# A change to a kernel

A Trainium2 kernel in raw Bass. Each change is traced through the code before it is run; then its result is given, and at the end why.

## The inputs

From the reference program:

~~~python
D_MODEL = 1024
BATCH = 1
SEQ = 128
DEPTH = 2
DEC_BATCH = 1
DEC_SEQ = 256
PAST_LEN = 128
GRID_W = 64
N_MOD = 9
FFN_HIDDEN = 2816
NORM_EPS = 1e-6
GLA_HEADS = 6
GLA_DK = 32
GLA_DV = 64
GLA_QK = GLA_HEADS * GLA_DK
GLA_WIDTH = GLA_HEADS * GLA_DV
GLA_RANK = 16
GLA_TAU = 16.0
GLA_CHUNK = 64
GLA_COLS = 2 * GLA_QK + 2 * GLA_WIDTH + 2 * GLA_RANK
HY_WIDTH = 256
HY_BANDS = 16
HY_EMB = 1 + 2 * HY_BANDS
HY_HIDDEN = 64
HY_CONV_W = 3
HY_TARGET = 1e-2
HY_FAST = 0.3
HY_SLOW = 1.5
HY_COLS = 3 * HY_WIDTH
RW_HEADS = 6
RW_N = 64
RW_WIDTH = RW_HEADS * RW_N
RW_DECAY_RANK = 32
RW_AAA_RANK = 32
RW_GATE_RANK = 64
RW_LN_EPS = 64e-5
RW_COLS = 3 * RW_WIDTH + 2 * RW_DECAY_RANK + RW_AAA_RANK + RW_GATE_RANK
MIX_WIDTH = GLA_WIDTH + HY_WIDTH + RW_WIDTH
IN_COLS = GLA_COLS + HY_COLS + RW_COLS
kernel_name = 'hymba_gla_hyena_rwkv7_flow_backbone_step'
~~~

## The kernel

This version passes the check below. Parts that the changes do not touch are left out, as marked.

~~~python
import math
from contextlib import ExitStack
import numpy as np
import concourse.bass as bass
from concourse import mybir
D_MODEL, DEPTH, N_MOD, FFN = 1024, 2, 9, 2816
CTX, LAT, GRID_W = 128, 256, 64
TOK = CTX + LAT
KT = D_MODEL // 128
C = 64
NCH = TOK // C
PADT = TOK + 4
# ... lines 13 to 32 left out
PAD_AT = (1, CTX + 3)
# ... lines 34 to 55 left out
class Steps:
    def __init__(self, names):
        self.names = names.split()
        self.at = 0
        assert len(set(self.names)) == len(self.names)
    def __getitem__(self, name):
        return self.names.index(name) + 1
    def step(self, name):
        assert self.names[self.at] == name, (self.names[self.at], name)
        self.at += 1
        return 1
def build(nc, x_in, cond, ada_w, ada_b, w1_in, w1_out, mix_in, mix_out, w2_in, w2_out, gains, final_gain, chan, lowrank_a,
# ... lines 68 to 73 left out
    def sb(scope, name, shape, dt=F32):
        names[0] += 1
        return scope.enter_context(nc.sbuf_tensor(f"{name}_{names[0]}", shape, dt))
    with stack:
# ... lines 78 to 92 left out
        PS = stack.enter_context(nc.psum_tensor("ps", [128, 8 * 512], F32))
        SEMS = [stack.enter_context(nc.semaphore(f"s{i}")) for i in range(24)]
        sem_range = range(min(s.num for s in SEMS), max(s.num for s in SEMS) + 1)
        assert len(sem_range) == len(SEMS)
        def cst(name, lo=0, hi=None, p0=0, p1=128):
            a, b = CONST[name]
            return CST[p0:p1, a + lo:(b if hi is None else a + hi)]
        def bank(b, n=512, p0=0, p1=128):
            return PS[p0:p1, b * 512:b * 512 + n]
        def chn(name, k=0, p0=0, p1=128):
            return CHN[p0:p1, CH[name] + k:CH[name] + k + 1]
        def mm(out, lhsT, rhs, start=True, stop=True):
            return nc.tensor.matmul(out, lhsT, rhs, start=start, stop=stop)
# ... lines 106 to 115 left out
        load_done, cond_done = SEMS[:2]
        with ExitStack() as scope, nc.Block() as block:
            CND = sb(scope, "cond", [128, KT, 2])
            @block.sync
            def _(sp):
                sp.dma_start(CND[:, :, :], cond).then_inc(cond_done, 16)
                sp.dma_start(X[:, :, :], x_in).then_inc(load_done, 16)
                sp.dma_start(CST[:, :], const).then_inc(load_done, 16)
                sp.dma_start(ADB[:, :], ada_b).then_inc(load_done, 16)
                sp.wait_ge(load_done, 48)
            @block.scalar
            def _(act):
                act.wait_ge(cond_done, 16)
                nc.scalar.activation(SCN[:, :, :], CND[:, :, :], ACT.Silu)
            @block.vector
            def _(dve):
                nc.vector.memset(EPS[:, 0:1], NORM_EPS)
                nc.vector.memset(EPS[:, 1:2], RW_LN_EPS)
        zero_semaphores()
        class Ada:
# ... lines 136 to 145 left out
            def products(self, pe, n):
                for i in range(self.at, min(self.at + n, self.groups * KT)):
                    g, kt, u = i // KT, i % KT, i // (KT // 2)
                    b = kt % (KT // 2)
                    if b == 0:
                        pe.wait_ge(self.raw_full[u % self.slots], 16 * (u // self.slots + 1))
                    last = mm(bank(self.banks[g], ADA_W, 0, 2), SCN[:, kt, :], self.RAW[:, u % self.slots, b * ADA_W:(b + 1) * ADA_W],
                              kt == 0, kt == KT - 1)
                    if b == KT // 2 - 1:
                        last.then_inc(self.used, 1)
                self.at = min(self.at + n, self.groups * KT)
            def row(self, act, g):
                act.wait_ge(self.used, 2 * g + 2)
                nc.scalar.activation(self.ROW[:, g, :], bank(self.banks[g], ADA_W, 0, 2), ACT.Copy).then_inc(self.row_done, 1)
# ... lines 160 to 172 left out
        def ada_stage(k, groups):
            with ExitStack() as scope, nc.Block() as block:
                ADA = Ada(scope, SEMS[0:9], 6, [g % 7 for g in range(groups)])
                @block.sync
                def _(sp):
                    ADA.load(sp, k * groups)
                @block.tensor
                def _(pe):
                    ADA.products(pe, groups * KT)
                    ADA.turn(pe, 7)
                @block.scalar
                def _(act):
                    for g in range(groups):
                        ADA.row(act, g)
                @block.vector
                def _(dve):
                    ADA.add_bias(dve, 7, k * groups, k * (groups * ADA_T) + 3 * KT)
# ... lines 190 to 200 left out
        def derived_parameters(dve, done):
# ... lines 202 to 204 left out
            nc.vector.tensor_scalar(DRV[:, 22:25], CHN[:, CH["k_a"]:CH["k_a"] + 3], -1.0, 1.0, ALU.mult, ALU.add).then_inc(done, 1)
        class Stream:
# ... lines 207 to 212 left out
            def load(self, sp, j, s, k, src, cols):
                if type(k) is not int or j + s * k >= 2:
                    sp.wait_ge(self.rest_ready, k * s + (j - 1))
                sp.dma_start(self.RAW[:, j % 2, 0:cols], src).then_inc(self.raw_full[j % 2], 16)
# ... lines 217 to 241 left out
        class Norm:
# ... lines 243 to 260 left out
            def heads(self, act):
                for dt in range(KT):
                    act.wait_ge(self.xn_done, 3 + dt)
                    nc.scalar.activation(HHI[:, dt, :], self.SQ[:, dt, :], ACT.Copy).then_inc(self.head_done, 1)
# ... lines 265 to 305 left out
                def _(sp):
                    if which == 0:
                        layer_parameters(sp, lay, par_done)
                    for u in range(g1):
                        W.load(sp, u, 2, 0, rows(w_mixo, lay * N_MIXO + u), 2048)
                    def in_pair(k, last):
                        for j in range(2):
                            W.load(sp, g1 + j, 2, k, rows(w_in, lay * N_IN + k * 2 + j), IN_COLS)
                    def out_quad(k, last):
                        for j in range(4):
                            W.load(sp, g2 + j, 4, k, rows(w_out, lay * N_OUT + k * 4 + j), OUT_COLS)
                    peeled(sp, N_IN // 2, in_pair)
                    peeled(sp, N_OUT // 4, out_quad)
# ... lines 319 to 425 left out
        def mix_in_stage(lay, P, PR):
            pb_done, pad_done = SEMS[11:13]
            with ExitStack() as scope, nc.Block() as block:
# ... lines 429 to 431 left out
                def _(sp):
                    W.load(sp, 0, 2, 0, rows(mix_in, lay * N_MIX), 2048)
                    W.load(sp, 1, 2, 0, rows(mix_in, lay * N_MIX + 1), 2048)
                    with sp.Fori(1, N_MIX // 2) as k:
                        for j in range(2):
                            W.load(sp, j, 2, k, rows(mix_in, lay * N_MIX + k * 2 + j), 2048)
                    W.load(sp, N_MIX - 1, 2, 0, rows(mix_in, lay * N_MIX + (N_MIX - 1)), 2048)
# ... lines 439 to 449 left out
                def _(act):
# ... lines 451 to 454 left out
                    def body(j, k, permuted):
# ... lines 456 to 458 left out
                        for t in range(2):
                            ps = bank(2 * j + t, TOK)
                            tile = k * 4 + (2 * j + t - (N_PLAIN if permuted else 0))
                            row = (PR if permuted else P)[:, ds(tile, 1), :].rearrange("p o t -> p (o t)")
                            nc.scalar.activation(row[:, PAD_AT[0]:PAD_AT[0] + CTX], ps[:, 0:CTX], ACT.Copy)
                            dst, src = row[:, PAD_AT[1]:PAD_AT[1] + LAT], ps[:, CTX:TOK]
                            if permuted:
                                dst = dst.rearrange("p (c r) -> p c r", r=LAT // GRID_W)
                                src = src.rearrange("p (r c) -> p c r", c=GRID_W)
# ... lines 468 to 471 left out
                def _(dve):
                    W.split_rest(dve, 0, 2, 0, 2048)
                    for at in (0, CTX + 1, CTX + 2, PADT - 1):
                        nc.vector.memset(P[:, :, at:at + 1], 0.0)
                        last = nc.vector.memset(PR[:, :, at:at + 1], 0.0)
                    last.then_inc(pad_done, 1)
                    N.normalise(dve)
                    def body(j, k, permuted):
                        if not (type(k) is int and k == N_MIX // 2):
                            W.split_rest(dve, j + 1, 2, k, 2048)
                    units(dve, body)
                @block.tensor
                def _(pe):
                    N.sums(pe)
                    def body(j, k, permuted):
                        pe.wait_ge(W.rest_ready, k * 2 + (j + 1))
                        if not (type(k) is int and k == 0):
                            pe.wait_ge(pb_done, k * 2 + (j - 1))
                        for t in range(2):
                            for kt in range(KT):
                                if type(k) is int and k == 0 and j == 0 and t == 0:
                                    pe.wait_ge(N.rest_done, kt + 1)
                                last = three_pass(bank(2 * j + t, TOK), *W.block(j, t * KT + kt), HHI[:, kt, :], HLO[:, kt, :],
                                                  kt == 0, kt == KT - 1)
                        last.then_inc(W.used, 1)
                    units(pe, body)
            zero_semaphores()
        CHUNKS = [(PAD_AT[0] - 1 if c < 2 else PAD_AT[1] - 1 - CTX) + C * c for c in range(NCH)]
        W386 = PADT - 2
# ... lines 501 to 503 left out
        def hyena_stage(lay, P):
            load_done, pe_done, act_done, dve_done = SEMS[0:4]
# ... lines 506 to 510 left out
            with ExitStack() as scope, nc.Block() as block:
# ... lines 512 to 521 left out
                PR = sb(scope, "products", [128, 4, SB])
# ... lines 523 to 528 left out
                def _(sp):
                    sp.dma_start(HC[:, :], hconst).then_inc(load_done, 16)
                    sp.dma_start(HW[:, :], rows(hy_w, lay)).then_inc(load_done, 16)
                @block.tensor
                def _(pe):
                    pe.wait_ge(load_done, 32)
# ... lines 535 to 575 left out
                def _(act):
# ... lines 577 to 588 left out
                    nc.scalar.activation(HHI[:, 3:5, :], OT[:, :, :], ACT.Copy).then_inc(act_done, AC.step("head"))
                @block.vector
                def _(dve):
                    for i in range(6):
                        row = P[:, T_HY + i, :]
# ... lines 594 to 609 left out
                    for i in (1, 2):
                        u = H[:, i - 1, :]
                        dve.wait_ge(pe_done, PE[f"h{i}"])
                        nc.vector.tensor_scalar(u, bank(i - 1, TOK, 0, HY_HID), chn("hy_b", i - 1, 0, HY_HID),
                                                chn("hy_f", i - 1, 0, HY_HID), ALU.add, ALU.mult).then_inc(dve_done, DV.step(f"a{i}"))
# ... lines 615 to 658 left out
        def shift_mix(dve, row, n, i, s, t, out, done, steps, name):
            nc.vector.tensor_tensor(s, row[:, 0:W386], row[:, 2:2 + W386], ALU.add)
            nc.vector.tensor_scalar(t, row[:, 1:1 + W386], DRV[0:n, ds(i, 1)], None, ALU.mult).then_inc(done, steps.step(name + "_s"))
            dve.wait_ge(done, steps[name + "_s"])
            for (a, b), ss, tt in zip(SEGS, seg2(s), seg2(t)):
                last = nc.vector.scalar_tensor_tensor(out[:, a:b], ss, DRV[0:n, ds(i + 11, 1)], tt, ALU.mult, ALU.add)
            last.then_inc(done, steps.step(name))
        def gla_stage(lay, P, PR, TG, AL):
            load_done, pe_done, act_done, dve_done = SEMS[0:4]
# ... lines 668 to 674 left out
            with ExitStack() as scope, nc.Block() as block:
                K1 = sb(scope, "k_tile1", [64, W386])
                XB = sb(scope, "decay_in", [128, 4, W386])
                EX = sb(scope, "exp", [128, 4, W386])
                CU = sb(scope, "cum", [128, 4, W386])
                EP = sb(scope, "exp_cum", [128, 4, W386])
                EN = sb(scope, "exp_minus_cum", [128, 4, W386])
# ... lines 682 to 691 left out
                SH = sb(scope, "shift_sum", [128, W386])
                SHT = sb(scope, "shift_own", [128, W386])
                QD, KD, O, SQ = XB, EX, EP[:, 0:3, 0:TOK], EN[:, 0:3, 0:TOK]
                OT = CU[:, 0:3, 0:TOK]
                @block.sync
                def _(sp):
                    for z, c in ((0, 2), (1, NCH - 1)):
                        sp.dma_start(SS[:, :, z, c, :], gla_s0[ds(lay, 1), :, z, :, :].rearrange("o p t v -> (o p) t v"))\
                            .then_inc(load_done, 16)
                    sp.wait_ge(dve_done, DV["s1"])
                    sp.dma_start(gla_out0[ds(lay, 1), :, :, :].rearrange("o p z v -> (o p) z v"), FIN[:, 0, :, :]).then_inc(load_done, 16)
                    sp.dma_start(gla_out1[ds(lay, 1), :, :, :].rearrange("o p z v -> (o p) z v"), FIN[0:64, 1, :, :]).then_inc(load_done, 16)
                    sp.wait_ge(load_done, 64)
                @block.tensor
                def _(pe):
# ... lines 707 to 715 left out
                    last.then_inc(pe_done, PE.step("vt"))
# ... lines 717 to 724 left out
                    for z in range(2):
                        for c in range(NCH):
                            e, tt = c % 2, c // 2
# ... lines 728 to 764 left out
                def _(act):
                    nc.scalar.activation(SG[:, :, :], P[:, T_G:T_G + 3, 1:1 + W386], ACT.Silu).then_inc(act_done, AC.step("silu"))
# ... lines 767 to 778 left out
                    act.wait_ge(pe_done, PE["vt"])
                    nc.scalar.activation(VT[:, :, :], PS[:, 4 * 512:7 * 512].rearrange("p (t c) -> p t c", t=3)[:, :, 0:GLA_W], ACT.Copy)\
                        .then_inc(act_done, AC.step("vt"))
# ... lines 782 to 792 left out
                    nc.scalar.activation(SQ, O, ACT.Square).then_inc(act_done, AC.step("sq"))
# ... lines 794 to 797 left out
                    nc.scalar.activation(HHI[:, 0:3, :], OT, ACT.Copy).then_inc(act_done, AC.step("head"))
                @block.vector
                def _(dve):
                    nc.vector.tensor_copy(K1[:, :], P[64:128, T_QK1, 1:1 + W386]).then_inc(dve_done, DV.step("k1"))
# ... lines 802 to 833 left out
                    last.then_inc(dve_done, DV.step("zero"))
                    dve.wait_ge(dve_done, DV["zero"])
                    dve.wait_ge(pe_done, PE["upd"])
                    dve.wait_ge(load_done, 32)
# ... lines 838 to 869 left out
                    shift_mix(dve, XALR[:, :], 32, 10, SH[0:32, :], SHT[0:32, :], AL[:, :], dve_done, DV, "al")
                    dve.wait_ge(act_done, AC["o"])
                    for t in range(2):
                        dve.wait_ge(pe_done, PE[f"inter{t}"])
                        for h in ((0, 1, 2, 3), (4, 5))[t]:
                            p = slice(64 * (h % 2), 64 * (h % 2) + 64)
                            last = nc.vector.tensor_tensor(O[p, h // 2, :], bank(4 + h % 4, TOK, p.start, p.stop), O[p, h // 2, :], ALU.add)
# ... lines 877 to 880 left out
                    nc.vector.tensor_tensor(SN[:, :, :], SN[:, :, :], O, ALU.mult).then_inc(dve_done, DV.step("on"))
                    dve.wait_ge(dve_done, DV["on"])
                    for a, b, at in ((0, CTX, 0), (CTX, TOK, CTX + 2)):
                        last = nc.vector.scalar_tensor_tensor(OT[:, :, a:b], SN[:, :, a:b], chn("gla_norm"), SG[:, :, at:at + b - a],
                                                              ALU.mult, ALU.mult)
                    last.then_inc(dve_done, DV.step("out"))
                    dve.wait_ge(act_done, AC["head"])
# ... lines 888 to 916 stand in the diff
                G2 = sb(scope, "g", [128, TOK])
                SIG = sb(scope, "sig_w", [128, 2, TOK])
                CUM = sb(scope, "cum", [128, 2, TOK])
                E1 = sb(scope, "decay_incl", [128, 2, TOK])
                E2 = sb(scope, "decay_inv", [128, 2, TOK])
                E3 = sb(scope, "decay_excl", [128, 2, TOK])
                AR = sb(scope, "ar", [128, 2, NCH, 2, C])
# ... lines 924 to 944 stand in the diff
                    return [(z, s, ((t, 1 - t), (2 + t, 5 - t))[s][z]) for z in Z2 for s in Z2 if t < 2 or s == 1]
                def pchn(name, k=0):
                    return CHN[:, ds(pr + (CH[name] + k), 1)]
                PROBS = [(c, e) for c in range(NCH) for e in Z2]
                @block.sync
                def _(sp):
                    sp.dma_start(ST[:, 0, 1:4:2, :], rw_s0[ds(lay * NP + pr, 1), :, :, :].rearrange("o p z v -> (o p) z v"))\
                        .then_inc(load_done, 16)
                    ADA.load(sp, ada_first)
                    sp.wait_ge(dve_done, DV["st1"])
                    sp.dma_start(rw_out[ds(lay * NP + pr, 1), :, :, :].rearrange("o p z v -> (o p) z v"), FIN[:, :, :])\
                        .then_inc(load_done, 16)
                    sp.wait_ge(load_done, 32)
                @block.tensor
                def _(pe):
                    pe.wait_ge(act_done, AC["w2"])
# ... lines 961 to 968 left out
                    last.then_inc(pe_done, PE.step("vt"))
                    ADA.products(pe, 3)
                    pe.wait_ge(dve_done, DV["kx2"])
                    mm(bank(4, TOK), cst("heads"), KX2[:, :]).then_inc(pe_done, PE.step("kk"))
                    ADA.products(pe, 3)
                    pe.wait_ge(dve_done, DV["rk"])
                    mm(bank(5, TOK), cst("heads"), RK[:, :]).then_inc(pe_done, PE.step("bonus"))
                    ADA.products(pe, 10)
                    for z in Z2:
                        pe.wait_ge(dve_done, DV[f"ab{z}"])
                        if z == 0:
                            pe.wait_ge(act_done, AC["kstd"])
                            pe.wait_ge(ADA.row_done, 2)
                        else:
                            pe.wait_ge(dve_done, DV["q0"])
                            pe.wait_ge(act_done, AC["bt0"])
                        for c, e in PROBS:
                            a, r = (BK[half(e), z, c, :, :].rearrange("p x t -> p (x t)"), AR[half(e), z, c, :, :].rearrange("p x t -> p (x t)"))
                            mm(PS[:, e * 1024 + c * 128:e * 1024 + c * 128 + 128], a, r)
                            mm(bank(6, TOK, 64 * e, 64 * e + 64)[:, c * C:c * C + C], AR[half(e), z, c, 0, :], BK[half(e), z, c, 0, :])
                            mm(bank(7, TOK, 64 * e, 64 * e + 64)[:, c * C:c * C + C], BK[half(e), z, c, 0, :], AR[half(e), z, c, 0, :])
# ... lines 990 to 1040 stand in the diff
                        pe.wait_ge(ADA.row_done, 4)
                    pe.wait_ge(act_done, AC["vt"])
                    for t in range(4):
                        pe.wait_ge(dve_done, DV[f"st{t - 1}" if t else "s9_1"])
                        if t == 0:
                            pe.wait_ge(load_done, 16)
                        now = chunks(t)
                        for z, s, c in now:
                            m = 2 * z + s
                            for e in Z2:
                                out = PS[half(e), m * 64:m * 64 + 64]
                                mm(out, AR[half(e), z, c, 0, :], ST[half(e), t % 2, m, :], True, False)
                                last = mm(out, MR[:, z, c, e, 0:C], UV[:, z, c, e, :], False, True)
                        last.then_inc(pe_done, PE.step(f"x{t}"))
                        ADA.products(pe, 1)
                        pe.wait_ge(dve_done, DV[f"x{t}"])
                        for z, s, c in now:
                            m = 2 * z + s
                            for e in Z2:
                                last = mm(bank(1 + e, 256, 0, 64)[:, m * 64:m * 64 + 64], Y[half(e), z, c, :], XS[half(e), m, :])
# ... lines 1061 to 1063 left out
                        if t < 3:
                            for z, s, c in now:
                                m = 2 * z + s
                                for e in Z2:
                                    last = mm(PS[half(e), 2560 + m * 64:2560 + m * 64 + 64], BT[:, z, c, e, :], UV[:, z, c, e, :])
                            last.then_inc(pe_done, PE.step(f"s{t}"))
                            ADA.products(pe, 1)
                        for z, s, c in now:
                            m = 2 * z + s
                            for e in Z2:
                                out = bank(3 + z, TOK, 64 * e, 64 * e + 64)[:, c * C:c * C + C]
                                mm(out, UV[:, z, c, e, :], MR[:, z, c, e, C:2 * C], True, False)
                                last = mm(out, ST[half(e), t % 2, m, :], AR[half(e), z, c, 1, :], False, True)
                        last.then_inc(pe_done, PE.step(f"o{t}"))
                        ADA.products(pe, 1)
                    ADA.products(pe, 48)
                    pe.wait_ge(dve_done, DV["o"])
                    mm(bank(0, TOK), cst("heads"), O[:, :]).then_inc(pe_done, PE.step("mu"))
# ... lines 1082 to 1087 stand in the diff
                    act.wait_ge(pe_done, PE["low"])
                    for z in Z2:
                        last = nc.scalar.activation(SIG[:, z, :], bank(z, TOK), ACT.Sigmoid, bias=pchn("w0", 3 * z))
                    last.then_inc(act_done, AC.step("sigw"))
                    nc.scalar.activation(AA[:, :], bank(2, TOK), ACT.Sigmoid, bias=pchn("a0")).then_inc(act_done, AC.step("siga"))
                    act.wait_ge(dve_done, DV["cum"])
                    nc.scalar.activation(E1[:, :, :], CUM[:, :, :], ACT.Exp, scale=-DECAY).then_inc(act_done, AC.step("e1"))
                    nc.scalar.activation(E2[:, :, :], CUM[:, :, :], ACT.Exp, scale=DECAY).then_inc(act_done, AC.step("e2"))
                    act.wait_ge(dve_done, DV["cx"])
                    nc.scalar.activation(E3[:, :, :], CX[:, :, :], ACT.Exp, scale=-DECAY).then_inc(act_done, AC.step("e3"))
                    nc.scalar.activation(G2[:, :], bank(3, TOK), ACT.Copy).then_inc(act_done, AC.step("g"))
                    act.wait_ge(pe_done, PE["vt"])
                    for z in Z2:
                        last = nc.scalar.activation(UV[64:128, z, :, :, :].rearrange("p c e v -> p (c e v)"), PS[64:128, 3072:3072 + 768], ACT.Copy)
                    last.then_inc(act_done, AC.step("vt"))
                    act.wait_ge(pe_done, PE["kk"])
                    act.wait_ge(dve_done, DV["kfloor"])
                    nc.scalar.activation(RS[:, :], RS[:, :], ACT.Sqrt).then_inc(act_done, AC.step("kstd"))
                    ADA.row(act, 0)
                    ADA.row(act, 1)
                    for z in Z2:
                        act.wait_ge(pe_done, PE[f"gram{z}"])
# ... lines 1110 to 1123 stand in the diff
                    act.wait_ge(pe_done, PE["o3"])
                    nc.scalar.activation(RS[:, :], bank(4, TOK), ACT.Copy).then_inc(act_done, AC.step("ob"))
                    if groups > 2:
                        ADA.row(act, groups - 1)
                    act.wait_ge(dve_done, DV["oc"])
                    nc.scalar.activation(RK[:, :], OC[:, :], ACT.Square).then_inc(act_done, AC.step("sq"))
                    act.wait_ge(pe_done, PE["var"])
                    nc.scalar.activation(RS[:, :], bank(1, TOK), ACT.Sqrt, scale=1.0 / RW_N, bias=cst_lneps).then_inc(act_done, AC.step("std"))
                    act.wait_ge(dve_done, DV["out"])
                    nc.scalar.activation(HHI[:, ds(pr + 5, 1), :].rearrange("p o t -> p (o t)"), OTU[:, :], ACT.Copy)\
                        .then_inc(act_done, AC.step("head"))
                @block.vector
                def _(dve):
                    def wait_own(name):
                        dve.wait_ge(dve_done, DV[name])
                    def tt(out, a, b, op, name):
                        return nc.vector.tensor_tensor(out, a, b, op).then_inc(dve_done, DV.step(name))
                    nc.vector.tensor_copy(A2[:, :], LRA[0:32, ds(pr * 128 + GLA_QK, 128)]).then_inc(dve_done, DV.step("a2"))
                    for i, name in enumerate("rkv"):
# ... lines 1143 to 1149 stand in the diff
                    tt(KX2[:, :], KX[:, :], KX[:, :], ALU.mult, "kx2")
                    dve.wait_ge(pe_done, PE["kk"])
                    nc.vector.tensor_scalar(RS[:, :], bank(4, TOK), 1e-24, None, ALU.max).then_inc(dve_done, DV.step("kfloor"))
                    dve.wait_ge(act_done, AC["siga"])
                    nc.vector.tensor_scalar(KM[:, :], AA[:, :], pchn("k_a"), DRV[:, ds(pr + 22, 1)], ALU.mult, ALU.add)\
                        .then_inc(dve_done, DV.step("kt"))
                    wait_own("kt")
                    tt(KM[:, :], k, KM[:, :], ALU.mult, "km")
                    wait_own("km")
                    nc.vector.scalar_tensor_tensor(RK[:, :], r, pchn("r_k"), KM[:, :], ALU.mult, ALU.mult).then_inc(dve_done, DV.step("rk"))
                    dve.wait_ge(act_done, AC["sigw"])
                    nc.vector.tensor_tensor_scan(CUM[:, 0, :], cst("scan", 0, TOK), SIG[:, 0, :], 0.0, ALU.mult, ALU.add)
                    nc.vector.tensor_tensor_scan(CUM[:, 1, ::-1], cst("scan", TOK, 2 * TOK)[:, ::-1], SIG[:, 1, ::-1], 0.0, ALU.mult, ALU.add)\
                        .then_inc(dve_done, DV.step("cum"))
                    wait_own("cum")
                    tt(CX[:, :, :], CUM[:, :, :], SIG[:, :, :], ALU.subtract, "cx")
                    dve.wait_ge(pe_done, PE["bonus"])
                    tt(BON[:, :], bank(5, TOK), v, ALU.mult, "bon")
                    dve.wait_ge(act_done, AC["kstd"])
                    nc.vector.reciprocal(RS[:, :], RS[:, :]).then_inc(dve_done, DV.step("kinv"))
                    wait_own("kinv")
                    tt(KK[:, :], KX[:, :], RS[:, :], ALU.mult, "kk")
                    wait_own("kk")
                    nc.vector.scalar_tensor_tensor(BN[:, :], KK[:, :], -1.0, AA[:, :], ALU.mult, ALU.mult).then_inc(dve_done, DV.step("bn"))
                    wait_own("bn")
                    dve.wait_ge(act_done, AC["e3"])
                    def ch(ap):
                        return ap.rearrange("p (c t) -> p c t", t=C)
                    for z in Z2:
                        nc.vector.tensor_tensor(AR[:, z, :, 0, :], ch(KK[:, :]), ch(E3[:, z, :]), ALU.mult)
                        nc.vector.tensor_tensor(AR[:, z, :, 1, :], ch(r), ch(E1[:, z, :]), ALU.mult)
                        nc.vector.tensor_tensor(BK[:, z, :, 0, :], ch(BN[:, :]), ch(E2[:, z, :]), ALU.mult)
# ... lines 1182 to 1209 stand in the diff
                            tt(Y[:, z, :, :], XQ[:, z, :, 1, :], ch(bank(4 * z + 2, TOK)), ALU.add, f"s{i}_{z}")
                    for t in range(4):
                        now = chunks(t)
                        ms = slice(0, 4) if t < 2 else slice(1, 4, 2)
                        dve.wait_ge(pe_done, PE[f"x{t}"])
                        nc.vector.tensor_copy(XS[:, ms, :], bank(0, 256).rearrange("p (m v) -> p m v", v=64)[:, ms, :])\
                            .then_inc(dve_done, DV.step(f"x{t}"))
                        dve.wait_ge(pe_done, PE[f"u{t}"])
                        for z, s, c in now:
                            a = (2 * z + s) * 64
                            last = nc.vector.tensor_copy(UV[0:64, z, c, :, :], PS[0:64, 512:1536].rearrange("p (e x) -> p e x", e=2)[:, :, a:a + 64])
# ... lines 1221 to 1224 left out
                        if t == 0:
                            dve.wait_ge(load_done, 16)
                        tt(TMP[:, ms, :], bank(5, 256).rearrange("p (m v) -> p m v", v=64)[:, ms, :], ST[:, t % 2, ms, :], ALU.add, f"t{t}")
# ... lines 1228 to 1239 left out
                    nc.vector.scalar_tensor_tensor(OC[:, :], bank(0, TOK), -1.0 / RW_N, O[:, :], ALU.mult, ALU.add).then_inc(dve_done, DV.step("oc"))
# ... lines 1241 to 1245 left out
                    nc.vector.tensor_scalar(OC[:, :], OC[:, :], pchn("ln_w"), pchn("ln_b"), ALU.mult, ALU.add).then_inc(dve_done, DV.step("ln"))
# ... lines 1247 to 1261 left out
        def layer(lay, groups):
            ffn_stage(lay, 0, w1_in, w1_out, None)
            with ExitStack() as mixer:
                TG = sb(mixer, "tanh_w_sig_g", [128, TOK])
                AL = sb(mixer, "a_low", [32, TOK])
                PR = sb(mixer, "p_rwkv", [128, N_TILES - N_PLAIN, PADT])
                with ExitStack() as plain:
                    P = sb(plain, "p", [128, N_PLAIN, PADT])
# ... lines 1270 to 1279 left out
        with ExitStack() as scope, nc.Block() as block:
            SQ = sb(scope, "square", [128, KT, TOK])
# ... lines 1282 to 1285 left out
            def _(sp):
                sp.dma_start(FG[:, :], final_gain).then_inc(gain_done, 16)
                sp.wait_ge(y_done, 2 + KT)
                sp.dma_start(y_out, SQ[:, :, :]).then_inc(out_done, 16)
                sp.wait_ge(out_done, 16)
            @block.scalar
            def _(act):
                for dt in range(KT):
                    nc.scalar.activation(SQ[:, dt, :], X[:, dt, :], ACT.Square).then_inc(sq_done, 1)
                act.wait_ge(sum_done, 1)
                nc.scalar.activation(STD[:, :], bank(7, TOK), ACT.Sqrt, scale=1.0 / D_MODEL, bias=cst_eps).then_inc(std_done, 1)
            @block.tensor
            def _(pe):
                for dt in range(KT):
                    pe.wait_ge(sq_done, dt + 1)
                    last = mm(bank(7, TOK), cst("ones"), SQ[:, dt, :], dt == 0, dt == KT - 1)
                last.then_inc(sum_done, 1)
            @block.vector
            def _(dve):
                dve.wait_ge(std_done, 1)
                nc.vector.reciprocal(RSTD[:, :], STD[:, :]).then_inc(y_done, 1)
                dve.wait_ge(y_done, 1)
                nc.vector.tensor_tensor(SQ[:, :, :], X[:, :, :], RSTD[:, :].unsqueeze(1).to_broadcast([128, KT, TOK]), ALU.mult)\
                    .then_inc(y_done, 1)
                dve.wait_ge(y_done, 2)
                dve.wait_ge(gain_done, 16)
                for dt in range(KT):
                    nc.vector.tensor_scalar(SQ[:, dt, :], SQ[:, dt, :], FG[:, dt:dt + 1], None, ALU.mult).then_inc(y_done, 1)
# ... lines 1314 to 1323 left out
    before = (t[:, None] < t[None, :], t[:, None] > t[None, :])
# ... lines 1325 to 1467 left out
~~~

## The check

Each version is built for the chip and then run in the instruction-level simulator with its race detector on. The run must end, and the outputs must be finite and agree with the reference within bounds. A version can fail by a data race, a semaphore race, a deadlock, NaN or inf, wrong values, a read of memory that it has not written, or a refusal by the build. The simulator fills memory that was never written with NaN and refuses most reads of bytes that still belong to an earlier tile.

## Change 1, to the kernel above

~~~diff
--- before.py
+++ after.py
@@ -888,29 +888,27 @@
                     nc.vector.tensor_tensor(HLO[:, 0:3, :], OT, HHI[:, 0:3, :].bitcast(F32), ALU.subtract).then_inc(dve_done, DV.step("rest"))
             zero_semaphores()
         def rwkv_stage(lay, pr, PR, TG, AL, groups):
-            load_done, pe_done, act_done, dve_done = SEMS[0:4]
+            load_done, pe_done, act_done, dve_done, pool_done = SEMS[0:5]
             Z2 = range(2)
             inv = [f"s{i}_{z}" for i in range(1, 10) for z in Z2]
             PE = Steps("low vt kk bonus gram0 gram1 " + " ".join(inv) + " " +
                        " ".join(f"x{t} u{t} s{t} o{t}" for t in range(3)) + " x3 u3 o3 mu var")
-            AC = Steps("w2 sigw siga e1 e2 e3 g vt kstd bt0 bt1 " + " ".join(f"s{i}_{z}" for i in (1, 2, 3, 5, 6) for z in Z2) +
+            AC = Steps("w2 sigw siga e1 e2 e3 g vt kstd bt0 bd0 bt1 bd1 " + " ".join(f"s{i}_{z}" for i in (1, 2, 3, 5, 6) for z in Z2) +
                        " ob sq std head")
             DV = Steps("a2 r_s r k_s k v_s v kx kx2 kfloor kt km rk cum cx bon kinv kk bn ab0 ab1 st_init "
-                       "mr0 d0 q0 mr1 d1 q1 " + " ".join(f"s{i}_{z}" for i in (1, 2, 3, 4, 7, 8, 9) for z in Z2) + " " +
+                       "d0 mr0 q0 d1 mr1 q1 " + " ".join(f"s{i}_{z}" for i in ("1", "2t", "2", "3") for z in Z2) +
+                       " s4b_0 s4b_1 s4_0 s4_1 " + " ".join(f"s{i}_{z}" for i in (6, 7, 8, 9) for z in Z2) + " " +
                        " ".join(f"x{t} u{t} t{t} st{t}" for t in range(3)) + " x3 u3 o oc rinv on ln bo out rest")
+            PL = Steps("zero et0 et1")
             DECAY = math.exp(-0.5)
             with ExitStack() as scope, nc.Block() as block:
                 W2 = sb(scope, "w2_g2", [128, 128])
                 A2 = sb(scope, "a2", [32, 128])
                 RKV = sb(scope, "rkv", [128, 3, TOK])
-                SH = sb(scope, "shift_sum", [128, W386])
-                SHT = sb(scope, "shift_own", [128, W386])
                 KX = sb(scope, "k_scaled", [128, TOK])
                 KX2 = sb(scope, "square", [128, TOK])
                 RS = sb(scope, "std", [128, TOK])
-                KK = sb(scope, "kk", [128, TOK])
                 AA = sb(scope, "a", [128, TOK])
-                BN = sb(scope, "b", [128, TOK])
                 KM = sb(scope, "k_mod", [128, TOK])
                 RK = sb(scope, "rk", [128, TOK])
                 BON = sb(scope, "bonus", [128, TOK])
@@ -924,21 +922,24 @@
                 BK = sb(scope, "bk", [128, 2, NCH, 2, C])
                 MR = sb(scope, "gram", [128, 2, NCH, 2, 2 * C])
                 BT = sb(scope, "bk_tok", [128, 2, NCH, 2, RW_N])
-                D = sb(scope, "d", [128, 2, NCH, C])
                 XQ = sb(scope, "power_and_q", [128, 2, NCH, 2, C])
-                ET = sb(scope, "e_t", [128, 2, NCH, C])
-                D2 = sb(scope, "d2", [128, 2, NCH, C])
-                D4 = sb(scope, "d4", [128, 2, NCH, C])
-                Y = sb(scope, "inverse_t", [128, 2, NCH, C])
+                BD = [sb(scope, f"diag_{i}", [128, 2, NCH, 128]) for i in range(5)]
                 UV = sb(scope, "uv", [128, 2, NCH, 2, RW_N])
                 ST = sb(scope, "state_t", [128, 2, 4, RW_N])
                 XS = sb(scope, "x_sum", [128, 4, RW_N])
                 TMP = sb(scope, "state_sum", [128, 4, RW_N])
                 FIN = sb(scope, "final_state", [128, 2, RW_N])
-                D8, GS, EX = D, D4, D2
-                ADA = Ada(scope, SEMS[4:11], 4 if groups <= 2 else 3, [6, 7, 0, 5, 6, 7][:groups])
+                CX, O, OC, OTU = SIG, KX, KX2, RK
+                KK, BN = KX, AA
+                def by_chunk(buf):
+                    return buf[:, :, :].rearrange("p z (c t) -> p z c t", t=C)
+                D, D2, D4, Y = by_chunk(CX), by_chunk(E2), by_chunk(E3), by_chunk(CUM)
+                ET, GS = by_chunk(RKV), D4
+                BT1, BD1, BD2, BT2, BET = BD
+                BD4, BT4, BD8, BQ, BEX = BT1, BD1, BD2, BT1, BD1
+                SH, SHT = (E[:, :, :].rearrange("p z t -> p (z t)")[:, 0:W386] for E in (E3, E2))
+                ADA = Ada(scope, SEMS[5:10], 2, [6, 7, 0, 5, 6, 7][:groups])
                 ada_first = lay * N_ADA + (ADA_FIRST + pr * groups)
-                CX, O, OC, OTU = SIG, KX, KX2, RK
                 def half(e):
                     return slice(64 * e, 64 * e + 64)
                 def chunks(t):
@@ -990,51 +991,56 @@
                             last = mm(bank(4 + e)[:, c * C:c * C + C], a, cst("istack", 0, 64, 64 * e, 64 * e + 64))
                         last.then_inc(pe_done, PE.step(f"gram{z}"))
                     def each(z, b, lhsT, rhs):
-                        for c, e in PROBS:
-                            last = mm(PS[half(e), b * 512 + c * C:b * 512 + c * C + C], lhsT(c, half(e)), rhs(c, half(e)))
+                        for c in range(NCH):
+                            last = mm(PS[:, b * 512 + c * C:b * 512 + c * C + C], lhsT[:, z, c, :], rhs(c))
                         return last
                     def q_of(z):
-                        return lambda c, h: XQ[h, z, c, 1, :]
+                        return lambda c: XQ[:, z, c, 1, :]
                     def t_of(z):
-                        return lambda c, h: XQ[h, z, c, 0, :]
+                        return lambda c: XQ[:, z, c, 0, :]
                     def of(buf, z):
-                        return lambda c, h: buf[h, z, c, :]
-                    for z in Z2:
-                        pe.wait_ge(dve_done, DV["q1"])
-                        pe.wait_ge(act_done, AC["bt1"])
-                        each(z, 4 * z + 2, t_of(z), of(D, z))
-                        each(z, 4 * z + 3, of(D, z), t_of(z)).then_inc(pe_done, PE.step(f"s1_{z}"))
+                        return lambda c: buf[:, z, c, :]
+                    for z in Z2:
+                        pe.wait_ge(act_done, AC[f"bd{z}"])
+                        pe.wait_ge(dve_done, DV["mr1"])
+                        if z:
+                            pe.wait_ge(dve_done, DV["q1"])
+                        else:
+                            pe.wait_ge(act_done, AC["bt1"])
+                        each(z, 4 * z + 2, BT1, of(D, z))
+                        each(z, 4 * z + 3, BD1, t_of(z)).then_inc(pe_done, PE.step(f"s1_{z}"))
                     for z in Z2:
                         pe.wait_ge(dve_done, DV[f"s1_{z}"])
                         pe.wait_ge(act_done, AC[f"s1_{z}"])
-                        each(z, 4 * z, of(D2, z), t_of(z))
-                        each(z, 4 * z + 1, of(D2, z), q_of(z))
-                        each(z, 4 * z + 2, t_of(z), of(D2, z)).then_inc(pe_done, PE.step(f"s2_{z}"))
+                        for c in range(NCH):
+                            mm(PS[:, 2048 * z + c * 128:2048 * z + c * 128 + 128], BD2[:, z, c, :], XQ[:, z, c, :, :].rearrange("p x t -> p (x t)"))
+                        each(z, 4 * z + 2, BT2, of(D2, z)).then_inc(pe_done, PE.step(f"s2_{z}"))
                     for z in Z2:
                         pe.wait_ge(dve_done, DV[f"s2_{z}"])
                         pe.wait_ge(act_done, AC[f"s2_{z}"])
-                        each(z, 4 * z + 3, of(D4, z), q_of(z))
-                        each(z, 4 * z + 2, t_of(z), of(D4, z)).then_inc(pe_done, PE.step(f"s3_{z}"))
+                        each(z, 4 * z + 3, BD4, q_of(z))
+                        each(z, 4 * z + 2, BT4, of(D4, z)).then_inc(pe_done, PE.step(f"s3_{z}"))
                     for z in Z2:
                         pe.wait_ge(dve_done, DV[f"s3_{z}"])
                         pe.wait_ge(act_done, AC[f"s3_{z}"])
-                        each(z, 4 * z + 3, of(D8, z), q_of(z)).then_inc(pe_done, PE.step(f"s4_{z}"))
+                        each(z, 4 * z + 3, BD8, q_of(z)).then_inc(pe_done, PE.step(f"s4_{z}"))
                         ADA.products(pe, 1)
                     for z in Z2:
+                        pe.wait_ge(dve_done, DV[f"s4b_{z}"])
+                        each(z, 4 * z + 2, BQ, lambda c: cst("istack")).then_inc(pe_done, PE.step(f"s5_{z}"))
+                        ADA.products(pe, 1)
+                    for z in Z2:
+                        pe.wait_ge(act_done, AC[f"s5_{z}"])
                         pe.wait_ge(dve_done, DV[f"s4_{z}"])
-                        each(z, 4 * z + 2, q_of(z), lambda c, h: cst("istack", 0, 64, h.start, h.stop)).then_inc(pe_done, PE.step(f"s5_{z}"))
-                        ADA.products(pe, 1)
-                    for z in Z2:
-                        pe.wait_ge(act_done, AC[f"s5_{z}"])
-                        each(z, 4 * z + 3, of(ET, z), of(GS, z)).then_inc(pe_done, PE.step(f"s6_{z}"))
+                        pe.wait_ge(pool_done, PL[f"et{z}"])
+                        each(z, 4 * z + 3, BET, of(GS, z)).then_inc(pe_done, PE.step(f"s6_{z}"))
                         ADA.products(pe, 1)
                     for i in (7, 8, 9):
                         for z in Z2:
                             if i == 7:
                                 pe.wait_ge(act_done, AC[f"s6_{z}"])
-                            else:
-                                pe.wait_ge(dve_done, DV[f"s{i - 1}_{z}"])
-                            each(z, 4 * z + 2, of(EX, z), q_of(z) if i == 7 else of(Y, z)).then_inc(pe_done, PE.step(f"s{i}_{z}"))
+                            pe.wait_ge(dve_done, DV[f"s{i - 1}_{z}"])
+                            each(z, 4 * z + 2, BEX, q_of(z) if i == 7 else of(Y, z)).then_inc(pe_done, PE.step(f"s{i}_{z}"))
                             ADA.products(pe, 1)
                     if groups > 2:
                         ADA.products(pe, 4)
@@ -1082,6 +1088,17 @@
                     ADA.turn(pe, 2)
                     pe.wait_ge(act_done, AC["sq"])
                     mm(bank(1, TOK), cst("heads"), RK[:, :]).then_inc(pe_done, PE.step("var"))
+                @block.gpsimd
+                def _(pool):
+                    for buf in BD:
+                        last = nc.gpsimd.memset(buf[:, :, :, :].rearrange("p z c t -> p (z c t)"), 0.0)
+                    last.then_inc(pool_done, PL.step("zero"))
+                    pool.wait_ge(pool_done, PL["zero"])
+                    for z in Z2:
+                        pool.wait_ge(dve_done, DV[f"q{z}"])
+                        for e in Z2:
+                            last = nc.gpsimd.tensor_copy(BET[half(e), z, :, 64 * e:64 * e + 64], ET[half(e), z, :, :])
+                        last.then_inc(pool_done, PL.step(f"et{z}"))
                 @block.scalar
                 def _(act):
                     nc.scalar.activation(W2[:, :], LRW[:, ds(pr * 128, 128)], ACT.Copy).then_inc(act_done, AC.step("w2"))
@@ -1110,14 +1127,21 @@
                         for e in Z2:
                             last = nc.scalar.activation(BT[:, z, :, e, :], bank(4 + e, TOK).rearrange("p (c v) -> p c v", v=RW_N), ACT.Copy)
                         last.then_inc(act_done, AC.step(f"bt{z}"))
-                    def copy(dst, b):
-                        return nc.scalar.activation(dst, bank(b, TOK).rearrange("p (c t) -> p c t", t=C), ACT.Copy)
-                    for i, buf, b in ((1, D2, 2), (2, D4, 2), (3, D8, 2), (5, GS, 2), (6, EX, 3)):
+                        act.wait_ge(pool_done, PL["zero"])
+                        act.wait_ge(dve_done, DV[f"d{z}"])
+                        for buf, src in ((BD1, D[:, z, :, :]), (BT1, XQ[:, z, :, 0, :])):
+                            for e in Z2:
+                                last = nc.scalar.activation(buf[half(e), z, :, 64 * e:64 * e + 64], src[half(e)], ACT.Copy)
+                        last.then_inc(act_done, AC.step(f"bd{z}"))
+                    for i, diag, plain, b in ((1, BD2, D2, 2), (2, BD4, D4, 2), (3, BD8, None, 2), (5, None, GS, 2), (6, BEX, None, 3)):
                         for z in Z2:
                             act.wait_ge(pe_done, PE[f"s{i}_{z}"])
-                            last = copy(buf[:, z, :, :], 4 * z + b)
-                            if i == 2:
-                                last = copy(XQ[:, z, :, 0, :], 4 * z)
+                            src = bank(4 * z + b, TOK).rearrange("p (c t) -> p c t", t=C)
+                            if diag is not None:
+                                for e in range(1 if i == 6 else 2):
+                                    last = nc.scalar.activation(diag[half(e), z, :, 64 * e:64 * e + 64], src[half(e)], ACT.Copy)
+                            if plain is not None:
+                                last = nc.scalar.activation(plain[:, z, :, :], src, ACT.Copy)
                             last.then_inc(act_done, AC.step(f"s{i}_{z}"))
                     for g in range(2, groups - 1):
                         ADA.row(act, g)
@@ -1143,7 +1167,7 @@
                         if i:
                             wait_own("rkv"[i - 1])
                         row = PR[:, ds(pr + (T_R - N_PLAIN + 3 * i), 1), :].rearrange("p o t -> p (o t)")
-                        shift_mix(dve, row, 128, pr + 3 * i, SH[:, :], SHT[:, :], RKV[:, i, :], dve_done, DV, name)
+                        shift_mix(dve, row, 128, pr + 3 * i, SH, SHT, RKV[:, i, :], dve_done, DV, name)
                     r, k, v = RKV[:, 0, :], RKV[:, 1, :], RKV[:, 2, :]
                     nc.vector.tensor_scalar(KX[:, :], k, pchn("k_k"), None, ALU.mult).then_inc(dve_done, DV.step("kx"))
                     wait_own("kx")
@@ -1182,28 +1206,48 @@
                         tt(BK[:, z, :, 1, :], ch(KM[:, :]), ch(E2[:, z, :]), ALU.mult, f"ab{z}")
                     nc.vector.memset(UV[0:64, :, :, :, :].rearrange("p z c e v -> p (z c e v)"), 0.0)
                     nc.vector.memset(ST[:, 0, 0:4:2, :], 0.0).then_inc(dve_done, DV.step("st_init"))
+                    def mask(name, w):
+                        return cst(name, w * C, w * C + C).unsqueeze(1).to_broadcast([128, NCH, C])
                     for z in Z2:
                         dve.wait_ge(pe_done, PE[f"gram{z}"])
+                        nc.vector.tensor_tensor(D[:, z, :, :], ch(bank(6, TOK)), mask("diag", z), ALU.mult)
+                        tt(XQ[:, z, :, 0, :], ch(bank(7, TOK)), mask("diag", 1 - z), ALU.mult, f"d{z}")
                         for e in Z2:
                             last = nc.vector.tensor_tensor(MR[:, z, :, e, :], PS[:, e * 1024:e * 1024 + 768].rearrange("p (n x) -> p n x", x=128),
                                                            cst("causal", z * 128, z * 128 + 128).unsqueeze(1).to_broadcast([128, NCH, 128]),
                                                            ALU.mult)
                         last.then_inc(dve_done, DV.step(f"mr{z}"))
-                        def mask(name, w):
-                            return cst(name, w * C, w * C + C).unsqueeze(1).to_broadcast([128, NCH, C])
-                        nc.vector.tensor_tensor(D[:, z, :, :], ch(bank(6, TOK)), mask("diag", z), ALU.mult)
-                        nc.vector.tensor_tensor(ET[:, z, :, :], ch(bank(7, TOK)), mask("off", 1 - z), ALU.mult)
-                        tt(XQ[:, z, :, 0, :], ch(bank(7, TOK)), mask("diag", 1 - z), ALU.mult, f"d{z}")
                         wait_own(f"d{z}")
-                        tt(XQ[:, z, :, 1, :], XQ[:, z, :, 0, :], cst("istack").unsqueeze(1).to_broadcast([128, NCH, C]), ALU.add, f"q{z}")
+                        nc.vector.tensor_tensor(XQ[:, z, :, 1, :], XQ[:, z, :, 0, :], cst("istack").unsqueeze(1).to_broadcast([128, NCH, C]), ALU.add)
+                        tt(ET[:, z, :, :], ch(bank(7, TOK)), mask("off", 1 - z), ALU.mult, f"q{z}")
                     for z in Z2:
                         dve.wait_ge(pe_done, PE[f"s1_{z}"])
-                        nc.vector.tensor_copy(XQ[:, z, :, 0, :], ch(bank(4 * z + 3, TOK))).then_inc(dve_done, DV.step(f"s1_{z}"))
+                        src = ch(bank(4 * z + 3, TOK))
+                        for e in Z2:
+                            nc.vector.tensor_copy(BT2[half(e), z, :, 64 * e:64 * e + 64], src[half(e)])
+                        nc.vector.tensor_copy(XQ[:, z, :, 0, :], src).then_inc(dve_done, DV.step(f"s1_{z}"))
+                    t4 = [PS[:, 2048 * z:2048 * z + 768].rearrange("p (c x t) -> p c x t", x=2, t=C) for z in Z2]
+                    for z in Z2:
+                        dve.wait_ge(pe_done, PE[f"s2_{z}"])
+                        for e in Z2:
+                            last = nc.vector.tensor_copy(BT4[half(e), z, :, 64 * e:64 * e + 64], t4[z][half(e), :, 0, :])
+                        last.then_inc(dve_done, DV.step(f"s2t_{z}"))
                     for i in (2, 3, 4):
                         for z in Z2:
                             dve.wait_ge(pe_done, PE[f"s{i}_{z}"])
-                            new = ch(bank(4 * z + (1 if i == 2 else 3), TOK))
+                            new = t4[z][:, :, 1, :] if i == 2 else ch(bank(4 * z + 3, TOK))
+                            if i == 4:
+                                for e in Z2:
+                                    last = nc.vector.tensor_tensor(BQ[half(e), z, :, 64 * e:64 * e + 64], XQ[half(e), z, :, 1, :], new[half(e)], ALU.add)
+                                last.then_inc(dve_done, DV.step(f"s4b_{z}"))
+                                continue
                             tt(XQ[:, z, :, 1, :], XQ[:, z, :, 1, :], new, ALU.add, f"s{i}_{z}")
+                    for z in Z2:
+                        wait_own(f"s4b_{z}")
+                        tt(XQ[:, z, :, 1, :], XQ[:, z, :, 1, :], ch(bank(4 * z + 3, TOK)), ALU.add, f"s4_{z}")
+                    for z in Z2:
+                        dve.wait_ge(pe_done, PE[f"s6_{z}"])
+                        nc.vector.tensor_copy(BEX[64:128, z, :, 64:128], ch(bank(4 * z + 3, TOK))[64:128]).then_inc(dve_done, DV.step(f"s6_{z}"))
                     for i in (7, 8, 9):
                         for z in Z2:
                             dve.wait_ge(pe_done, PE[f"s{i}_{z}"])
~~~

### Trace

1. Hunks in order.
- Header: `pool_done` is SEMS[4]. Step lists gain `bd0 bd1`, `s2t`, `s4b`, `s6` and a PL list. SH, SHT, KK and BN lose their own tensors.
- Tensors: D, ET, D2, D4, Y are dropped. Five `BD` tensors [128,2,6,128] are added. D lies on SIG, D2 on E2, D4/GS on E3, Y on CUM, ET on RKV, KK on KX, BN on AA, SH on E3, SHT on E2. ADA moves to SEMS[5:10] with 2 slots.
- PE: `each` uses 128-row block-diagonal weights; s2 writes `2048*z + c*128`; waits are rewritten.
- Pool: memsets of BD, and copies ET to BET.
- ACT: bd copies; the s-loop writes diagonal halves.
- DVE: order d, mr, q; BT2, BT4, BQ and half of BEX are written.

2. Step lists against code. The DVE list is d0 mr0 q0 d1 mr1 q1, s1, s2t, s2, s3, s4b_0 s4b_1, s4_0 s4_1, s6, s7, s8, s9. The code emits d, mr, q per z; s1; s2t for both z; then i=2 and i=3; i=4 emits s4b for both z and `continue`s; then s4, then s6, before the 7-8-9 loop. It matches. ACT emits bt0 bd0 bt1 bd1, then s1, s2, s3, s5, s6: a match. Pool emits zero et0 et1.

3. ADA semaphores. `ada_stage` gives 9 for 6 slots and the old stage 7 for 4 slots, so three beyond the slots. Here 2+3=5, and SEMS[5:10] has 5, apart from SEMS[4]. Can two slots deadlock? With 6 groups there are 12 units, and the printed `products` waits `raw_full[u % 2] >= 16*(u//2+1)`. Unit 2 needs unit 0's `used`, which PE posts at its fourth product, awaiting of SP only unit 0's load. The ST load is issued before `ADA.load`, so `load_done` 16 does not hang on it. No cycle; the body of `load` is left out.

4. Space. Added: 5*6144 = 30720 bytes. Removed: SH, SHT 3088; KK, BN 3072; five tensors of 3072 = 15360; in all 21520. One or two ADA slots go as well, of 4*ADA_W*4 bytes each. ADA_W is not printed. At 512 a slot is 8192, so growth is about 1 KiB with three old slots and negative with four. The total cannot be formed from the printed lines.

5. Early aliases. SH/SHT: does ACT write E2/E3 while a shift still reads them? ACT's e1 and e2 follow `DV["cum"]`, and e3 follows cx, both beyond step `v`. KK on KX and BN on AA are same-index in-place ops, after `wait_own("kinv")` and `wait_own("kk")`; KX's reader kx2 and AA's reader kt precede them. SIG becomes D at d0, after DVE waited `AC["e3"]`, whose activation was the last reader of CX. All are ordered.

6. ET on RKV. `by_chunk(RKV)` has a first free dim of 3, and ET uses rows 0 and 1, which are r and k. The last reads of r are the AR products and of k the km product, both DVE ops before ab1. v is row 2 and stays intact. Pool reads ET after `DV[f"q{z}"]`, the increment on the ET write itself.

7. Zeroes. Who fills the off-diagonal blocks? Pool memsets all five buffers, and ACT waits `PL["zero"]` before BD1/BT1. PE waits bd. DVE's first write to a BD buffer, BT2, waits pe s1_z, which waited bd_z. Each Q7 core keeps its own partitions in both the memset and the copy, and pool waits its own `zero` besides. Ordered.

8. Gram and s1. gram1 on PE waits q0, and q0 is now on the read of bank 7 for ET, so banks 6 and 7 are free; bt0 frees 4 and 5. s1_0 waits bd0, mr1, bt1 but not q1: it writes banks 2 and 3, whose last readers are mr1, while DVE may read bank 7. Different banks. Its operands BT1, BD1, D and XQ x=0 for z=0 were finished at d0/bd0. s1_1 adds q1, freeing bank 7, and writes 6 and 7. When DVE overwrites XQ x=0 at s1_0, ACT's bd0 read of it is finished because PE waited bd0.

9. s2. The rhs `XQ[:, z, c, :, :]` is T2 then Q, 128 columns. For z=0: c=0 at 0, c=3 at 384..511, c=4 at 512, c=5 at 640..767; none crosses a bank. z=1 takes banks 4 and 5, last read by bt1, already awaited. DVE's view `(c x t)` takes x=0 as D2*T2 and x=1 as D2*Q, the values once held in banks 4z and 4z+1.

10. Reuse of BD buffers. BD4 overwrites BT1 after pe s2_z; BT1's reader was s1_z. BT4 overwrites BD1 likewise. BD8 overwrites BD2 after pe s3_z. BQ overwrites BD4 after pe s4_z, whose reader was s3_z. BEX overwrites BT4 after pe s6_z. The Trainium skill's TensorE page says matmuls complete in program order, so each semaphore covers the earlier reader. D4 becomes GS after pe s5_z.

11. s3 to s5. s3 writes bank 4z+3 after `DV["s2_z"]`, past DVE's s1 read, and bank 4z+2 after act s2_z. s3 also needs BT4: s2t precedes s2 in the DVE count. s4b computes Q plus bank 4z+3 into BQ; s4 repeats the sum into XQ after `wait_own`, from unchanged inputs. s5 writes 4z+2 while DVE may read 4z+3: different banks. s6 overwrites 4z+3 only after `DV["s4_z"]`.

12. s6. ACT reads bank 4z+3 on partitions 0-63 and DVE the same bank on 64-127, unordered. Is that a bank conflict? The skill's PSUM page states that collisions are per bank and 32-partition quadrant, with different quadrants measured clean. These are quadrants 0,1 against 2,3. Both writes go to disjoint parts of BEX. In the passing version, ACT's UV copy of banks 6/7 on partitions 64-127 stands beside ADA products on rows 0-1 of bank 6, with no printed wait between. s7 waits both sides.

13. ADA bank 0 products begin after s4_0 on PE, which follows s3_0 in the DVE count, hence after the t4 reads. Banks 0 and 5 have no later reader in s4 to s9. `row_done` 4 still guards the x stage.

14. Algebra. Block-diagonal weights times stacked halves give each half its own product; s5 with the full `istack` yields each half's transpose. The rest is finite and multiplied by true zeros. Pool touches SBUF only. Y on CUM is written after all exp reads.

15. Weighing. No fault appears on the printed lines. The riskiest new access is the split read of bank 4z+3 at s6, closed by `for e in range(1 if i == 6 else 2)` against `[64:128]`, together with s7's two waits. Space in the six-group case remains the unseen risk. The forecast is a pass.

Verdict before the run: it passes the check (chance of passing: 85 in 100).

### Result

The version passed the check.

## Why change 1 passed

A near version failed with a data race:

~~~text
RaceCondition: Single-core race (core 0)
WRITE(power_and_q_90) without proper synchronization with prior op READ(power_and_q_90) which is DVE instruction #396, but this WRITE is only synchronized with DVE instructions through #394.
Prior Instruction I-4178 : DVE TensorTensor wait:S[s1]>=13 out=[dt.float32@diag_0_91_set:[[1536, 64], [128, 6], [1, 64]]] in=[dt.float32@power_and_q_90_set+64:[[1536, 64], [128, 6], [1, 64]], dt.float32@ps_set+1536:[[4096, 64], [1, 384]]] op=AluOpType.add 
[cut]
~~~

From that version to this one:

~~~diff
--- before.py
+++ after.py
@@ -898,5 +898,5 @@
             DV = Steps("a2 r_s r k_s k v_s v kx kx2 kfloor kt km rk cum cx bon kinv kk bn ab0 ab1 st_init "
                        "d0 mr0 q0 d1 mr1 q1 " + " ".join(f"s{i}_{z}" for i in ("1", "2t", "2", "3") for z in Z2) +
-                       " s4b_0 s4_0 s4b_1 s4_1 " + " ".join(f"s{i}_{z}" for i in (6, 7, 8, 9) for z in Z2) + " " +
+                       " s4b_0 s4b_1 s4_0 s4_1 " + " ".join(f"s{i}_{z}" for i in (6, 7, 8, 9) for z in Z2) + " " +
                        " ".join(f"x{t} u{t} t{t} st{t}" for t in range(3)) + " x3 u3 o oc rinv on ln bo out rest")
             PL = Steps("zero et0 et1")
@@ -1241,5 +1241,9 @@
                                     last = nc.vector.tensor_tensor(BQ[half(e), z, :, 64 * e:64 * e + 64], XQ[half(e), z, :, 1, :], new[half(e)], ALU.add)
                                 last.then_inc(dve_done, DV.step(f"s4b_{z}"))
+                                continue
                             tt(XQ[:, z, :, 1, :], XQ[:, z, :, 1, :], new, ALU.add, f"s{i}_{z}")
+                    for z in Z2:
+                        wait_own(f"s4b_{z}")
+                        tt(XQ[:, z, :, 1, :], XQ[:, z, :, 1, :], ch(bank(4 * z + 3, TOK)), ALU.add, f"s4_{z}")
                     for z in Z2:
                         dve.wait_ge(pe_done, PE[f"s6_{z}"])
~~~

The easiest place to break is the fourth inverse step. BQ and the new Q both come from the same old Q: the `BQ[half(e), z, ...]` adds read `XQ[half(e), z, :, 1, :]`, and the later `tt(XQ[:, z, :, 1, :], ..., f"s4_{z}")` overwrites it. Both run on DVE. `wait_own(f"s4b_{z}")`, with the increment on the second of the two half adds, orders both reads before the write; the `continue` keeps the write out of the loop.

The near version lacked both lines, so `tt` followed the reads at once. Its message fits: a read of `power_and_q_90` at offset 64, with `ps` at 1536, which is bank 3, so z=0, and `S[s1]>=13`, the count of `s4_0` in the PE list. The output `diag_0` is BQ. The text of the write is cut, but the `s4_0` `tt` is the only printed write to that part of XQ after this read.

The deciding rule comes from the message: the checker wants synchronization even for a write after a read on one engine, here DVE. The Vector page measures stale same-engine read-after-write and does not report this order.

The other risks close too: PE waits `s4_{z}` before bank 4z+3 is overwritten, and s7 waits both writers of BEX.

On a chip. No chip run of this version is shown, and a pass in the simulator leaves that open.

The trace in hindsight. The forecast was right. Step 11 decided the place that the near version broke: it names the repeated sum "after `wait_own`, from unchanged inputs". Step 15 ranked the split read of bank 4z+3 as riskier; that read is also sound.

Step 7 is false in "Each Q7 core keeps its own partitions in both the memset and the copy". The memset starts at partition 0, but the copy for e=1 starts at 64, so core 0 serves 64-79 there, which core 4 cleared. The order rests only on `pool.wait_ge(pool_done, PL["zero"])`.

The recounted space stands: 30720 added, 21520 removed, 9200 before the ADA slots. The result settles the doubt about space and the unprinted body of `load`, for the build and simulator only.

To carry over. When a change makes one Vector instruction read a buffer that the next overwrites, check for a wait on the last reader's own increment. When Pool instructions on one buffer start at different partitions and share some of their partitions, look for a wait between them.
